# A change to a kernel

A Trainium2 kernel in raw Bass. Each change is traced through the code before it is run; then its result is given, and at the end why.

## The inputs

From the reference program:

~~~python
D_MODEL = 1024
BATCH = 1
SEQ = 512
DEPTH = 1
GLA_HEADS = 4
GLA_DK = 128
GLA_DV = 256
GLA_GATE_RANK = 16
GLA_TAU = 16.0
GLA_CHUNK = 64
NSA_HEADS = 8
NSA_GROUPS = 2
NSA_REP = NSA_HEADS // NSA_GROUPS
NSA_DH = 64
NSA_CMP_LEN = 32
NSA_CMP_STRIDE = 16
NSA_SLC_LEN = 64
NSA_N_SEL = 16
NSA_WINDOW = 512
NSA_Q_BLOCK = 128
D_FF = 2816
RMS_EPS = 1e-6
NEG = -1e30
GLA_QK_W = GLA_HEADS * GLA_DK
GLA_V_W = GLA_HEADS * GLA_DV
NSA_Q_W = NSA_HEADS * NSA_DH
NSA_KV_W = NSA_GROUPS * NSA_DH
NSA_GATE_W = NSA_HEADS * 3
IN_SPLITS = (GLA_QK_W, GLA_QK_W, GLA_V_W, GLA_V_W, GLA_GATE_RANK,
             NSA_Q_W, NSA_KV_W, NSA_KV_W, NSA_KV_W, NSA_KV_W, NSA_KV_W, NSA_KV_W,
             NSA_GATE_W, D_MODEL, D_MODEL)
IN_WIDTH = 4 * GLA_QK_W // 2 + 2 * GLA_V_W + GLA_GATE_RANK + NSA_Q_W + 6 * NSA_KV_W + NSA_GATE_W + 2 * D_MODEL
GRID_W = 64
D_MIX = D_MODEL
D_CONV = D_MIX // 2
D_ATTN = D_MIX - D_CONV
HEAD_DIM = 64
N_HEADS = D_ATTN // HEAD_DIM
CONV_WIDTH = 31
def setup_inputs(seed=0):
    out = dict(first_inputs(seed))
    for name, value in second_inputs(seed + 1).items():
        if name != "x":
            out[name + "_2"] = value
    return out
def setup_inputs(seed=0):
    import zlib
    import numpy as np
    out = dict(_drawn_inputs(seed))
    spreads = {}
    factors = {'nsa_cmp_pe_k': 8.0,
     'norm1_g_2': 8.0,
     'q_norm_g_2': 8.0,
     'k_norm_g_2': 8.0,
     'rpb_2': 8.0,
     'dw_bias_2': 20.001,
     'conv_ln_g_2': 29.197,
     'conv_ln_b_2': 31.276,
     'norm2_g_2': 5.865}
    for name, (base, spread) in spreads.items():
        noise = np.random.default_rng([zlib.crc32(name.encode()), seed]).standard_normal(out[name].shape)
        drawn = base * np.exp(spread * noise) if base else spread * noise
        out[name] = jnp.asarray(drawn.astype(out[name].dtype))
    for name, factor in factors.items():
        out[name] = (out[name] * factor).astype(out[name].dtype)
    return out
~~~

## The kernel

This version passes the check below. Parts that the changes do not touch are left out, as marked.

~~~python
from contextlib import ExitStack
import numpy as np
import concourse.bass as bass
from concourse import mybir
ALU = mybir.AluOpType
ACT = mybir.ActivationFunctionType
F32 = mybir.dt.float32
F32R = mybir.dt.float32r
I32 = mybir.dt.int32
AX = mybir.AxisListType
P = 128
S = 512
TT = S // P
D = 1024
KD = D // P
FF = 2816
KF = FF // P
EPS = 1e-6
NEG = -1e30
GH, DK, DV, RANK, TAU, CH = 4, 128, 256, 16, 16.0, 64
NCH = S // CH
NH, NG, DH = 8, 2, 64
NR = NH // NG
CL, CST = 32, 16
NCMP = (S - CL) // CST + 1
NCP = 32
GATE_ROW = 32
GW, GR, NAC = 64, 8, 16
# ... lines 29 to 35 left out
GV, GQ, GK, MISC = 0, 8, 12, 16
KCT, VCT, VST, VWT, KST, KWT, NQ, GRR = 17, 18, 19, 20, 21, 22, 23, 27
# ... lines 38 to 44 left out
NBANK = 4
class Phase:
    def __init__(self, name, nt, k, c0, t0, b0):
        self.name, self.nt, self.k, self.c0, self.t0, self.b0 = name, nt, k, c0, t0, b0
# ... lines 49 to 68 left out
PH, NCHUNK, NTILE, NBLOCK = plan()
# ... lines 70 to 124 left out
def grid_bias(rpb):
    out = np.full((QC, GR, 3, NH, KC, GR), NEG, np.float32)
    for pat, i in enumerate((0, 1, 3)):
        for c in range(QC):
            col = QC * i + c
            first = min(max(col - NAC // 2, 0), GW - NAC)
# ... lines 131 to 134 left out
def two_blocks_kernel(nc, A):
    with ExitStack() as ctx:
        def sb(name, shape, dt=F32, scope=ctx):
            return scope.enter_context(nc.sbuf_tensor(name, shape, dt))
        sems = {}
        def sem(name):
            if name not in sems:
                sems[name] = ctx.enter_context(nc.semaphore(name))
            return sems[name]
# ... lines 144 to 148 left out
        xT = sb("xT", [P, KD, S])
# ... lines 150 to 153 left out
        aL = sb("aL", [P, KD, S], F32R)
        sq = sb("sq", [P, 2, S])
# ... lines 156 to 164 stand in the diff
        vsS = sb("vsS", [P, TT, P], F32, sc1)
        vwS = sb("vwS", [P, TT, P], F32, sc1)
        gates = sb("gates", [P, TT, 3 * NH], F32, sc1)
# ... lines 168 to 174 stand in the diff
            w1v = sb("w1v", [P, CL, DH], F32, early)
        kin = [kin_[:, i] for i in range(2)]
        with ExitStack() as gla:
            bT = sb("bT", [P, GH, S], F32, gla)
# ... lines 179 to 184 left out
            st = sb("st", [P, NCH - 1, DV], F32, gla)
# ... lines 186 to 192 stand in the diff
            cmx = sb("cmx", [P, TT, NG], F32, nsa)
            nmx = sb("nmx", [P, 2, 2, NG], F32, nsa)
            rsum = sb("rsum", [P, 2, 2, NG], F32, nsa)
# ... lines 196 to 206 stand in the diff
        sc1.close()
        with ExitStack() as ffn:
            fH = sb("fH", [P, KF, S], F32R, ffn)
            fL = sb("fL", [P, KF, S], F32R, ffn)
# ... lines 211 to 234 left out
        B = [ctx.enter_context(nc.psum_tensor(f"bank{i}", [P, S], F32)) for i in range(8)]
# ... lines 236 to 251 left out
        PER_R = len(WINDOWS)
        NSTEPS = [(r, j) for r in range(NR) for j in range(PER_R)]
# ... lines 254 to 273 left out
        def upd_bank(c):
            half = (c // 2) % 2
            return (B[6], B[7], B[4], B[2])[2 * (c // 4) + c % 2][:, half * DV:(half + 1) * DV]
        ALPHA_BANK = (4, 5, 4, 6)
        R_UNITS = (5, 3, 5, 3)
# ... lines 279 to 281 left out
        M_DONE = (1, 2, 4, 5)
# ... lines 283 to 288 stand in the diff
        def in1_bank(t):
            return {4: 6, 5: 7, 6: 5, 7: 4}.get(t, t % NBANK)
        def gu1_bank(t):
            return {4: 6, 5: 7, 6: 5, 7: 4}.get(t, (PH["gu1"].t0 + t) % NBANK)
        block = ctx.enter_context(nc.Block())
        @block.sync
        def _(sp):
            def load(c_slot, c_wait, block0):
                if c_wait is not None:
                    sp.wait_ge(sem("w_lo"), c_wait)
                sp.dma_start(raw[:, c_slot, :], A["w"][:, bass.ds(block0 * P, CW)])\
                    .then_inc(sem(f"w_landed{c_slot}"), 16)
            def grid_bias(n):
                sp.dma_start(bmk[:, n // 2, (n % 2) * 4:(n % 2) * 4 + 4, :], A["bias"][:, n // 2, (n % 2) * 4:(n % 2) * 4 + 4, :])\
                    .then_inc(sem("bias_landed"), 16)
# ... lines 304 to 318 stand in the diff
                if p.name == "in2":
                    for j in range(p.nt):
                        load((p.c0 + j) % 2, p.c0 + j - 1, p.b0 + j * CB)
                        if j == 3:
                            sp.wait_ge(sem("ffn1_done"), 1)
# ... lines 324 to 333 left out
            for kt in range(KD):
                sp.wait_ge(sem("bank_free"), NBANK + PH["dn2"].t0 + kt + 1)
# ... lines 336 to 338 left out
        def _(pool):
# ... lines 340 to 360 left out
            def linked(ins):
                nonlocal links
                links += 1
# ... lines 364 to 371 stand in the diff
                linked(pool.tensor_tensor(rs, rs, t, ALU.mult))
            def head_gated(h):
# ... lines 374 to 380 stand in the diff
            for h in range(GH):
                low((m + 2 * h) % 2, m + 2 * h + 1)
                head_gated(h)
                if h < GH - 1:
                    low((m + 2 * h + 1) % 2, m + 2 * h + 2)
                    head_root(h + 1)
            pool.wait_ge(sem("gla_fin"), 2 * GH)
# ... lines 388 to 392 left out
            def add_taps(t, n):
                for u in range(t, t + n):
                    pool.wait_ge(sem("conv_mul"), u + 1)
                    pool.wait_ge(sem("conv_add"), u + 1)
                    pool.tensor_tensor(yT[:, 3, :], yT[:, 3, :], tmp[:, u % 2, :], ALU.add)\
                        .then_inc(sem("conv_add"), 1)
# ... lines 399 to 404 left out
        def _(act):
# ... lines 406 to 426 left out
            def gemm(p, evict=None, mid=None, sums=None):
                def body(it, tiles, base, last=False, mid=None):
                    q = 0
                    for t in range(tiles):
                        while q < p.last_chunk(t):
                            if sums is not None and q == p.last_chunk(t) - 1:
                                act.wait_ge(sem("chunk_done"), it * p.nc4 + (p.c0 + q + 1))
                                square(sums * KD + t, lambda: B[(p.t0 + t) % NBANK][:], it)
                            ahead(p, base * p.nc4 // 4 + q, it, last)
                            q += 1
                        if mid is not None and t < 2:
                            mid[t]()
                        if evict is not None:
                            evict(it, base + t)
                n4 = p.nt // 4
                if mid is not None:
                    body(0, 4, 0, mid=mid)
                    with act.Fori(1, n4) as it:
                        body(it, 4, 0)
                elif p.name == PHASES[-1][0]:
                    with act.Fori(0, n4 - 1) as it:
                        body(it, 4, 0)
                    body(n4 - 1, 4, 0, True)
                else:
                    with act.Fori(0, n4) as it:
                        body(it, 4, 0)
                if p.nt % 4:
                    body(0, p.nt % 4, n4 * 4)
            def square(n, src, it=0, wait=None):
# ... lines 456 to 459 left out
                act.activation(sq[:, n % 2, :], src(), ACT.Square).then_inc(sem("sq_ready"), 1)
            def rsqrt(n, bank, width, summed, r=nr[:], guess=None):
                act.wait_ge(*summed)
                act.activation(r, bank, ACT.Ln, scale=1.0 / width, bias=vec("eps")).then_inc(sem("ln_ready"), 1)
                act.wait_ge(sem("ln_ready"), n)
                act.activation(r if guess is None else guess, r, ACT.Exp, scale=-0.5).then_inc(sem("nr_ready"), 1)
            def high_of_x(use, gain, ready=None, norm=None, beside=False, kts=range(KD)):
                for kt in kts:
# ... lines 468 to 471 left out
                    if beside:
                        square(norm * KD + kt, lambda: xT[:, kt, :])
                for kt in range(KD if norm is not None and not beside else 0):
                    square(norm * KD + kt, lambda: xT[:, kt, :])
            def load_constants(part):
# ... lines 477 to 487 stand in the diff
                    if n >= 2:
                        act.wait_ge(sem("sq_used"), n - 1)
                    act.activation(B[6 + n % 2][:], xT[:, n, :], ACT.Square).then_inc(sem("sq_ready"), 1)
            act.wait_ge(sem("first_landed"), 16)
            act.activation(wH[:, 0, 0:HALF], raw[:, 0, 0:HALF], ACT.Copy).then_inc(sem("first_hi"), 1)
# ... lines 493 to 495 left out
            act.activation(wH[:, 0, HALF:CW], raw[:, 0, HALF:CW], ACT.Copy).then_inc(sem("w_hi"), 1)
# ... lines 497 to 504 left out
            def group(p, base, tiles=4):
                for q in range(tiles * p.nc4 // 4):
                    ahead(p, base * p.nc4 // 4 + q)
# ... lines 508 to 514 left out
            rsqrt(1, B[4][:], D, (sem("sum_ready"), 1))
# ... lines 516 to 519 left out
            for j in range(4):
# ... lines 521 to 523 left out
                if j == 2:
                    act.dma_start(w1k[:], A["w1k"].rearrange("p (l o) -> p l o", o=DH)).then_inc(sem("small_landed"), 16)
                if j == 3:
                    act.dma_start(w1v[:], A["w1v"].rearrange("p (l o) -> p l o", o=DH)).then_inc(sem("small_landed"), 16)
# ... lines 528 to 534 left out
            group(p, 12)
            act.wait_ge(sem("cmp_hid"), 1)
# ... lines 537 to 542 stand in the diff
                    act.wait_ge(sem("b_ready"), h - 1)
                lnb = tmp[:, h % 2, :]
                act.activation(lnb, B[ALPHA_BANK[h]][:], ACT.Abs, bias=vec("b_alpha", h)).then_inc(sem("la_act"), 1)
                act.wait_ge(sem("la_act"), 3 * h + 1)
                act.activation(lnb, lnb, ACT.Exp, scale=-1.0).then_inc(sem("la_act"), 1)
                act.wait_ge(sem("la_act"), 3 * h + 2)
# ... lines 549 to 559 stand in the diff
                bh = bT[:, bass.ds(h, 1), :]
                act.wait_ge(sem("gla_head"), h + 1)
                act.activation(qe[:], bh, ACT.Exp, scale=1 / TAU).then_inc(sem("gla_exp"), 1)
                act.activation(ke[:], bh, ACT.Exp, scale=-1 / TAU).then_inc(sem("gla_exp"), 1)
                act.activation(dec[:], bT[:, bass.ds(h, 1), CH - 1::CH], ACT.Exp, scale=1 / TAU)\
                    .then_inc(sem("gla_exp"), 1)
                act.activation(tmp[:], pj[:, bass.ds(h * 2 + GV, 2), :], ACT.Copy).then_inc(sem("gla_v"), 1)
                act.wait_ge(sem("gla_dif"), h + 1)
                act.activation(kd[:], kd[:], ACT.Exp, scale=1 / TAU).then_inc(sem("gla_exp"), 1)
# ... lines 569 to 576 left out
                for e in range(2):
                    act.wait_ge(sem("gla_o"), h * 2 + (e + 1))
# ... lines 579 to 591 stand in the diff
                if n >= 2:
                    act.wait_ge(sem("r_silu"), n - 1)
                act.activation(tmp[:, n % 2, :], pj[:, GRR + n, :], ACT.Tanh, scale=0.5).then_inc(sem("r_tanh"), 1)
# ... lines 595 to 645 left out
            def gate_and_split():
                gate(sgn, 2 * KD)
                act.wait_ge(sem("nsa_out"), NR)
                for kt in range(KD // 2):
                    act.activation(onH[:, kt, :], pj[:, NQ + kt, :], ACT.Copy).then_inc(sem("on_hi"), 1)
# ... lines 651 to 658 left out
            rsqrt(2, narrow(B[4]), D, (sem("sum_ready"), 2), root, narrow(B[5]))
# ... lines 660 to 662 left out
            ahead(PH["gu1"], 1)
            high_of_x("h2", "g_ffn_pre", "res1", None, kts=range(6, KD))
            for kt in range(KD):
# ... lines 666 to 679 stand in the diff
                    act.preload_act_table_set("silu_and_others")
                    ahead(p, 0, 1)
                    silu(0, 0)
                    high_f(0, 0)
                    silu(0, 1)
                    ahead(p, 1, 1)
                    high_f(0, 1)
                    ahead(p, 2, 1)
                    silu(1, 0)
                    high_f(1, 0)
                    silu(1, 1)
                    ahead(p, 3, 1)
                    high_f(1, 1)
                else:
                    ahead(p, 0)
                    ahead(p, 1)
                    rsqrt(*norm)
                    ahead(p, 2)
                    silu(0, 0)
                    high_f(0, 0)
                    silu(0, 1)
                    ahead(p, 3)
                    high_f(0, 1)
                with act.Fori(2 if by_k else 1, p.nt // 4) as it:
                    for j in range(2):
                        ahead(p, 2 * j, it)
# ... lines 706 to 712 stand in the diff
            high_of_x("h3", "g_norm1", "res2", 4, True)
            p = PH["in2"]
            w = PV_AT["dw"] + 3 * TAPS
            def evicted(t):
                act.wait_ge(sem("bank_free"), NBANK + p.t0 + t + 1)
# ... lines 718 to 721 left out
            def square_of_head(kind, pp):
                if pp:
                    act.wait_ge(sem("qk_sum"), pp)
                else:
                    act.wait_ge(sem("sum_ready"), 5)
                act.activation(sq[:, "qk".index(kind), :], pk[:, slot_of(kind, pp), :], ACT.Square).then_inc(sem("qk_sq"), 1)
# ... lines 728 to 759 left out
                    act.wait_ge(sem("conv_add"), u)
# ... lines 761 to 770 left out
            rsqrt(5, B[6][:], D, (sem("sum_ready"), 5), nr[:], B[5][:])
# ... lines 772 to 815 left out
            rsqrt(6, narrow(B[7]), S, (sem("sum_ready"), 7), root)
# ... lines 817 to 852 left out
            def square_and_high(t):
                square(n5 + 4 + t, lambda: xT[:, t, :], wait=(sem("bank_free"), NBANK + q.t0 + t + 1))
                if t == 4:
                    act.wait_ge(sem("out2_conv"), 1)
                act.activation(aH[:, (t + 4) % KD, :], xT[:, t, :], ACT.Copy, scale=vec("g_norm2", t)).then_inc(sem("h4_hi"), 1)
# ... lines 858 to 864 left out
            for t in range(4, KD - 1):
# ... lines 866 to 872 stand in the diff
            def tile_products(p, it, base, tiles, H, L, first=None, mid=None, turn=0, after=None, order=None, alone=None, idle=False):
                for t in range(tiles):
                    if mid is not None and t == 2:
                        mid()
                    if not idle:
                        pe.wait_ge(sem("bank_free"), it * 4 + (p.t0 + base + t + 1))
# ... lines 879 to 898 left out
            def gemm(p, H=aH, L=aL, first=None, mid=None, turn=0):
                n4 = p.nt // 4
                if first is not None:
                    tile_products(p, 0, 0, 4, H, L, first, mid, turn)
                with pe.Fori(0 if first is None else 1, n4) as it:
                    tile_products(p, it, 0, 4, H, L, turn=turn)
                if p.nt % 4:
                    tile_products(p, 0, n4 * 4, p.nt % 4, H, L)
# ... lines 907 to 930 left out
                token_sums(bank, sq[:, (used - 1) % 2, :], False, True).then_inc(sem("sum_ready"), 1)
# ... lines 932 to 941 left out
                pe.matmul(bank[:], ones, ssum[:], start=True, stop=True).then_inc(sem("sum_ready"), 1)
# ... lines 943 to 947 left out
            def group(g, tiles=4, **kw):
                tile_products(p, 0, 4 * g, tiles, aH, aL, **kw)
# ... lines 950 to 986 left out
            pe.wait_ge(sem("small_landed"), 16 * 5)
            pe.wait_ge(sem("kin_ready"), 4)
# ... lines 989 to 998 left out
            pe.wait_ge(sem("v_S"), 2)
# ... lines 1000 to 1012 left out
            pe.wait_ge(sem("cmp_out"), 1 + NG)
# ... lines 1014 to 1018 left out
            with pe.Fori(0, GH) as h:
                at = [0]
                def gate_products():
                    n = R_UNITS[at[0]]
                    first = sum(R_UNITS[:at[0]])
# ... lines 1024 to 1026 left out
                pe.wait_ge(sem("gla_head"), h + 1)
# ... lines 1028 to 1061 left out
                    mm.then_inc(sem("gla_o"), 1)
                gate_products()
# ... lines 1064 to 1070 stand in the diff
            def gate_products(n):
                for u in range(done[0], done[0] + n):
                    mm = beside(PH["mgn"], u // (4 * KD), 4, MBANK, (u % (4 * KD),), 1)
# ... lines 1074 to 1096 stand in the diff
                    if r:
                        pe.wait_ge(sem("nsa_pTS"), r * T_OF_R)
# ... lines 1099 to 1111 left out
            def values(r, j):
# ... lines 1113 to 1120 left out
                for n, (br, i, kt) in enumerate(key_blocks(j)):
                    for g in range(NG):
                        mm = pe.matmul(out[rows[g], i * P:(i + 1) * P], vv[br][:, kt, rows[g]], pT[:, g, n * P:(n + 1) * P],
                                       start=False, stop=(br == 1 and kt == i), skip_group_check=True)
                mm.then_inc(sem("nsa_pv"), 1)
# ... lines 1126 to 1132 stand in the diff
                        pe.wait_ge(sem("gla_head"), GH + 1)
                    gate_products((M_LAST if NSTEPS[s][0] == NR - 1 else M_UNITS)[NSTEPS[s][1]])
                elif s == len(NSTEPS):
# ... lines 1136 to 1151 left out
            for k in range(KD):
# ... lines 1153 to 1157 left out
                for t in range(4):
                    if k == 0:
                        pe.wait_ge(sem("bank_free"), p.t0 + t + 1)
# ... lines 1161 to 1167 left out
            for t in range(4, 8):
                if t == 6:
                    pe.wait_ge(sem("bank_free"), NBANK + p.t0 + 1)
                tile_products(p, 0, t, 1, aH, aL, alone=B[gu1_bank(t)], idle=True,
# ... lines 1172 to 1178 stand in the diff
            idle_products(2)
            p = PH["in2"]
            def add_up(k):
                pe.wait_ge(sem("sq_ready"), 4 * KD + k + 1)
                pe.matmul(B[6][:], ones, sq[:, k % 2, :], start=(k == 0), stop=(k == KD - 1),
                          skip_group_check=True).then_inc(sem("sq_used" if k < KD - 1 else "sum_ready"), 1)
# ... lines 1185 to 1227 left out
            def scores(s, between=None):
                pp, i = s // TT, s % TT
                if i == 0:
                    pe.wait_ge(sem("qk_normed"), 2 * (pp + 1))
                pe.wait_ge(sem("na_max"), 2 * s)
                for hf in range(2):
                    out = B[2][:, hf * GR * KC:(hf + 1) * GR * KC] if between else B[2 + hf][:, 0:GR * KC]
                    pe.matmul(out, pk[heads[hf], slot_of("q", pp), i * P:(i + 1) * P],
                              pk[heads[hf], slot_of("k", pp), KEY_BASE[i] * GR:(KEY_BASE[i] + KC) * GR],
                              start=True, stop=True, skip_group_check=True).then_inc(sem("na_s"), 1)
                    if between and hf == 0:
                        between()
                        pe.wait_ge(sem("na_s"), 2 * s + 1)
# ... lines 1241 to 1311 left out
                        pe.matmul(B[7][:], ones, ssum[:], start=True, stop=True).then_inc(sem("sum_ready"), 1)
# ... lines 1313 to 1324 left out
            for n, (t, k) in enumerate(OUT2):
# ... lines 1326 to 1336 left out
                    token_sums(B[7], ssum, True, True).then_inc(sem("sum_ready"), 1)
# ... lines 1338 to 1367 left out
                H, L = (aH[:, k, :], aL[:, k, :]) if k < 4 else (mH[:, k - 4, :], mL[:, k - 4, :])
# ... lines 1369 to 1381 left out
                    mm.then_inc(sem("out2_tile"), 1)
# ... lines 1383 to 1389 stand in the diff
            def link(ins):
                chain[0] += 1
                ins.then_inc(sem("dve_link"), 1)
# ... lines 1393 to 1399 stand in the diff
                dve.wait_ge(sem("nr_ready"), n)
# ... lines 1401 to 1403 left out
            def clear_sum(n):
                if n:
                    dve.wait_ge(sem("sum_ready"), n)
                link(dve.memset(ssum[:], 0.0))
            def add_square(n, it=0):
                dve.wait_ge(sem("sq_ready"), it * 4 + (n + 1))
                dve.wait_ge(sem("sq_used"), it * 4 + n)
                dve.tensor_tensor(ssum[:], ssum[:], sq[:, n % 2, :], ALU.add).then_inc(sem("sq_used"), 1)
            def norm(n, bank, guess=nr):
# ... lines 1413 to 1477 left out
            def group(g, tiles=4):
                for t in range(4 * g, 4 * g + tiles):
                    dve.wait_ge(sem("chunk_done"), p.c0 + t + 1)
                    slot = t + IN1_FIRST if t < IN1_EARLY else t - IN1_EARLY
                    dve.tensor_tensor(pj[:, slot, :], B[(p.t0 + t) % NBANK][:], nr[:], ALU.mult)\
                        .then_inc(sem("bank_free"), 1)
# ... lines 1484 to 1487 left out
            for i, (tile, pe_name) in enumerate(((KCT, "pe_k"), (VCT, "pe_v"))):
                for a in range(CL // CST):
# ... lines 1490 to 1492 left out
                    dve.tensor_tensor(kin[i][:, a * CST:(a + 1) * CST, :], src, pos, ALU.add).then_inc(sem("kin_ready"), 1)
            group(2)
            dve.wait_ge(sem("v_T"), 2)
            dve.tensor_copy(vsS[:], B[4][:].rearrange("p (t c) -> p t c", t=TT)).then_inc(sem("v_S"), 1)
            dve.tensor_copy(vwS[:], B[5][:].rearrange("p (t c) -> p t c", t=TT)).then_inc(sem("v_S"), 1)
            group(3)
            dve.wait_ge(sem("ct_landed"), 48)
            def log_gate(h):
                dve.wait_ge(sem("la_act"), 3 * h + 3)
                link(dve.tensor_scalar(bT[:, h, :], B[ALPHA_BANK[h]][:], vec("b_alpha", h), 0.0, ALU.add, ALU.min))
                link(dve.tensor_tensor(bT[:, h, :], bT[:, h, :], tmp[:, h % 2, :], ALU.subtract))
                dve.tensor_tensor_scan(bT[:, h, :], cst("reset"), bT[:, h, :], 0.0, ALU.mult, ALU.add)\
                    .then_inc(sem("b_ready"), 1)
            log_gate(0)
# ... lines 1507 to 1512 stand in the diff
            dve.tensor_copy(kcT[:, 0:NCMP], B[6][:, 0:NCMP]).then_inc(sem("cmp_out"), 1)
            for g in range(NG):
                dve.tensor_copy(vcS[g * NCP:g * NCP + NCMP, g * DH:(g + 1) * DH], B[(7, 5)[g]][0:NCMP, 0:DH])\
                    .then_inc(sem("cmp_out"), 1)
            group(5)
# ... lines 1518 to 1523 stand in the diff
            def beside(p, it, per, t, bank, first):
                dve.wait_ge(sem("chunk_done"), it * per + (p.c0 + t + 1))
                dve.tensor_tensor(pj[:, bass.ds(it * per + (first + t), 1), :], bank[:].unsqueeze(1), nr[:].unsqueeze(1), ALU.mult)\
# ... lines 1527 to 1529 left out
            with dve.Fori(0, GH) as h:
# ... lines 1531 to 1537 left out
                dve.tensor_tensor(ke[:], pj[:, bass.ds(h + GK, 1), :], ke[:], ALU.mult).then_inc(sem("gla_qk"), 1)
                dve.wait_ge(sem("gla_exp"), h * 4 + 4)
                dve.tensor_tensor(kd[:], pj[:, bass.ds(h + GK, 1), :], kd[:], ALU.mult).then_inc(sem("gla_qk"), 1)
# ... lines 1541 to 1556 left out
                dve.tensor_scalar(pj[:, bass.ds(h + GQ, 1), :], B[0][:].unsqueeze(1), vec("gla_g", 0), None, ALU.mult)
                dve.tensor_scalar(pj[:, bass.ds(h + GK, 1), :], B[1][:].unsqueeze(1), vec("gla_g", 1), None, ALU.mult).then_inc(sem("gla_raw"), 1)
                gate_tile(h, 1)
                dve.wait_ge(sem("gla_ms"), h + 1)
# ... lines 1561 to 1566 stand in the diff
            dve.tensor_tensor(gcmp, gcmp, maskc[:, :, :, 0:1].to_broadcast([P, TT, NG, NR]), ALU.mult).then_inc(sem("gates_valid"), 1)
            def compressed(r):
                for g in range(NG):
                    dve.wait_ge(sem("nsa_s"), r * PER_R * NG + g + 1)
# ... lines 1571 to 1590 left out
            def masked_max(r, j):
# ... lines 1592 to 1594 left out
                for g in range(NG):
                    dve.wait_ge(sem("nsa_s"), (r * PER_R + j) * NG + g + 1)
                    for u, (_, i, cols) in enumerate(windows(j)):
                        dve.tensor_tensor_reduce(out=pS[:, k % 2, g, cols], in0=B[SBANK[g]][:, cols], in1=biasg[g][:, S - (i + 1) * P:S],
                                                 scale=-2.0 ** -r, scalar=3e38, op0=ALU.add, op1=ALU.min,
# ... lines 1600 to 1617 left out
            def gate_out(r, t):
                if r * 4 + t == KD:
                    dve.wait_ge(sem("gla_fin"), 2 * GH)
                beside(PH["mgn"], r, 4, t, B[MBANK[t % 2]], 0)
            for s, (r, j) in enumerate(NSTEPS):
# ... lines 1623 to 1630 left out
                if s:
                    copied(*NSTEPS[s - 1])
                if j == 0:
# ... lines 1634 to 1639 stand in the diff
                        .then_inc(sem("r_silu"), 1)
            copied(*NSTEPS[-1])
            dve.wait_ge(sem("gla_fin"), 2 * GH)
# ... lines 1643 to 1673 left out
            def residual_and_low(src, gain, name, use, next_gain, spread, lows_last=False):
                dve.wait_ge(sem("root_spread"), spread)
                for kt in range(KD):
# ... lines 1677 to 1679 left out
                    dve.tensor_tensor(xT[:, kt, :], xT[:, kt, :], tmp[:, kt % 2, :], ALU.add).then_inc(sem(name), 1)
# ... lines 1681 to 1684 left out
            token_root(2, B[4], D, narrow(B[5]))
            residual_and_low(zT, "g_mix_post", "res1", "h2", "g_ffn_pre", 1)
            clear_sum(2)
# ... lines 1688 to 1718 stand in the diff
            residual_and_low(z2T, "g_ffn_post", "res2", "h3", "g_norm1", 2, True)
            dve.wait_ge(sem("res2"), KD)
            dve.sem_inc(sem("ffn1_done"), 1)
            norm(5, B[6], B[5])
            dve.sem_inc(sem("sq_used"), 1)
            p = PH["in2"]
            steps = [0]
            def out_of_psum(t):
# ... lines 1727 to 1730 left out
                if kind in "ag":
                    dve.tensor_tensor(dst, bank, nr[:], ALU.mult).then_inc(sem("bank_free"), 1)
# ... lines 1733 to 1761 left out
            def masked_max(s):
# ... lines 1763 to 1767 left out
                for hf in range(2):
# ... lines 1769 to 1771 left out
                    dve.tensor_tensor_reduce(out=p2[:, s % 3, hf, :], in0=src, in1=bmk[:, (0, 1, 1, 2)[i], 2 * pp + hf, :],
                                             scale=-1.0, scalar=3e38, op0=ALU.add, op1=ALU.min, accum_out=nm2[:, s, hf:hf + 1])\
# ... lines 1774 to 1824 left out
                    dve.wait_ge(sem("sum_ready"), 4)
# ... lines 1826 to 1834 left out
                    dve.wait_ge(sem("conv_add"), TAPS + 1)
# ... lines 1836 to 1840 left out
            dve.wait_ge(sem("sum_ready"), 6)
# ... lines 1842 to 1904 left out
            def add_attended(t):
# ... lines 1906 to 1909 left out
                dve.tensor_tensor(xT[:, t, :], B[OUT2_BANK[t]][:], xT[:, t, :], ALU.add).then_inc(sem("bank_free"), 1)
            def low_of_out(t):
                dve.wait_ge(sem("h4_hi"), t + 1)
                a = (t + 4) % KD
                dve.scalar_tensor_tensor(aL[:, a, :], xT[:, t, :], vec("g_norm2", t), aH[:, a, :].bitcast(F32),
                                         ALU.mult, ALU.subtract).then_inc(sem("h4_lo"), 1)
# ... lines 1916 to 1925 left out
            add_attended(KD - 1)
# ... lines 1927 to 1933 stand in the diff
                dve.tensor_tensor(xT[:, t, :], B[(p.t0 + t) % NBANK][:], xT[:, t, :], ALU.add).then_inc(sem("bank_free"), 1)
def lay_out(inputs):
# ... lines 1936 to 1956 left out
    gu1 = blocks(pairs(f["w_ffn_gate"], f["w_ffn_up"]))
# ... lines 1958 to 1964 left out
    def cols(v):
# ... lines 1966 to 1997 left out
~~~

## The check

Each version is built for the chip and then run in the instruction-level simulator with its race detector on. The run must end, and the outputs must be finite and agree with the reference within bounds. A version can fail by a data race, a semaphore race, a deadlock, NaN or inf, wrong values, a read of memory that it has not written, or a refusal by the build. The simulator fills memory that was never written with NaN and refuses most reads of bytes that still belong to an earlier tile. The race detector takes semaphore waits and drains, with what follows from them, as order. Queue order serves between TensorE's matmuls and transposes, except in the row-tile case below; on another engine it does not order a compute instruction's write after an earlier compute instruction's read, whatever the distance. It also counts as data races, when nothing orders them, two engines on one PSUM bank and 32-partition quadrant, reads included; two matmuls from different row tiles of one tiling mode into one bank and quadrant; and two Pool instructions in which different Q7 cores both read or both write the same 16 partitions, the cores being counted from each operand's start partition. A wait on an engine's compute instruction covers its earlier compute instructions. Most reads of SBUF or PSUM bytes last written under another tensor's name are refused, padding included.

## Change 1, to the kernel above

~~~diff
--- before.py
+++ after.py
@@ -156,9 +156,14 @@
         tmp = sb("tmp", [P, 2, S])
         nx = sb("nx", [P, S])
         nr = sb("nr", [P, S])
+        with ExitStack() as over:
+            keys_too = sb("keys_too", [P, S], F32R, over)
         nt_ = sb("nt_", [P, S])
         ssum = sb("ssum", [P, S])
         sc1 = ExitStack()
+        with ExitStack() as over:
+            sb("under_keys", [P, MISC, S], F32, over)
+            keys = sb("keys", [P, KWT + 1 - MISC, S], F32R, over)
         pj = sb("pj", [P, 35, S], F32, sc1)
         kcT = sb("kcT", [P, NCP], F32, sc1)
         vcS = sb("vcS", [NG * NCP, P], F32, sc1)
@@ -168,7 +173,8 @@
         hid = sb("hid", [P, 2, NCMP], F32, sc1)
         w2k = sb("w2k", [P, DH], F32, sc1)
         w2v = sb("w2v", [P, DH], F32, sc1)
-        wa2 = sb("wa2", [RANK, GH * DK], F32, sc1)
+        spare = sb("spare", [P, S], F32, sc1)
+        wa2 = spare[0:RANK, :]
         with ExitStack() as early:
             kin_ = sb("kin", [P, 2, CL, NCMP], F32, early)
             w1k = sb("w1k", [P, CL, DH], F32, early)
@@ -186,7 +192,7 @@
             dec = sb("dec", [P, NCH], F32, gla)
         with ExitStack() as nsa:
             sb("bT_kept", [P, GH, S], F32, nsa)
-            qst = sb("qst", [P, 2, S], F32, nsa)
+            qst = sb("qst", [P, 2, NG, S], F32R, nsa)
             pS = sb("pS", [P, 2, NG, S], F32, nsa)
             pT = sb("pT", [P, NG, S], F32, nsa)
             scS = sb("scS", [P, TT, NG, NCP], F32, nsa)
@@ -196,11 +202,12 @@
             gsc = sb("gsc", [P, 2, 2, NG], F32, nsa)
             csum = sb("csum", [P, TT, NG], F32, nsa)
             cgsc = sb("cgsc", [P, TT, NG], F32, nsa)
+            kcx = sb("kcx", [P, NG, 2, NCP], F32R, nsa)
         with ExitStack() as mrg:
             sb("to_a_row_too", [P, 64], F32, mrg)
             onH = sb("onH", [P, KD // 2, S], F32R, mrg)
             onL = sb("onL", [P, KD // 2, S], F32R, mrg)
-        rs4 = pj[:, KCT:KCT + GH, :]
+        rs4 = [sq[:, 0, :], sq[:, 1, :], ssum[:], spare[:]]
         sg = pj[:, 0:KD, :]
         sgn = pj[:, KD:2 * KD, :]
         zT = pj[:, KD:2 * KD, :]
@@ -283,6 +290,12 @@
         OG_ROOM = KD - sum(M_DRAIN)
         MBANK = (1, 7)
         SBANK, TBANK, OBANK = (2, 3), (0, 4), (5, 6)
+        def over_slot(n):
+            return keys[:, n - MISC, :]
+        KX = {(0, 0, 0): over_slot(KCT), (0, 1, 0): over_slot(VCT), (0, 1, 1): over_slot(VST), (0, 0, 1): over_slot(KST),
+              (1, 0, 0): over_slot(VWT), (1, 1, 0): keys_too[:], (1, 1, 1): over_slot(MISC), (1, 0, 1): over_slot(KWT)}
+        KSRC = (pj[:, KST, :], pj[:, KWT, :])
+        group_rows = [slice(g * DH, (g + 1) * DH) for g in range(NG)]
         P_OF_R = (PER_R - 1) * NG
         T_OF_R = P_OF_R + 1
         HALF = CW // 2
@@ -304,15 +317,16 @@
             for p in PH.values():
                 n4 = p.nt // 4
                 if p.c0 == 0:
-                    def x_tile(kt):
-                        sp.dma_start(xT[:, kt, :], A["x"][kt * P:(kt + 1) * P, :]).then_inc(sem(f"x_landed{kt}"), 16)
-                    x_tile(0)
+                    def x_tiles(kt, n):
+                        sp.dma_start(xT[:, kt:kt + n, :], A["x"][kt * P:(kt + n) * P, :].rearrange("(a p) s -> p a s", p=P))\
+                            .then_inc(sem(f"x_landed{kt}"), 16)
+                    x_tiles(0, 1)
                     sp.dma_start(raw[:, 0, 0:HALF], A["w"][:, 0:HALF]).then_inc(sem("first_landed"), 16)
-                    x_tile(1)
+                    x_tiles(1, 1)
                     sp.dma_start(raw[:, 0, HALF:CW], A["w"][:, HALF:CW]).then_inc(sem("w_landed0"), 16)
                     load(1, None, p.starts4[1])
-                    for kt in range(2, KD):
-                        x_tile(kt)
+                    for kt in range(2, KD, 2):
+                        x_tiles(kt, 2)
                     sp.dma_start(ct[:, 0:2 * P], A["ct"][:, 0:2 * P]).then_inc(sem("ones_landed"), 16)
                     for j in range(2, 4):
                         load(j % 2, j - 1, p.starts4[j])
@@ -364,8 +378,8 @@
                 ins.then_inc(sem("pool_link"), 1)
                 pool.wait_ge(sem("pool_link"), links)
             def head_root(h):
-                pool.wait_ge(sem("gla_rs"), 2)
-                rs, t = rs4[:, h, :], nx[:]
+                pool.wait_ge(sem("gla_rs"), GH + h + 1)
+                rs, t = rs4[h], nx[:]
                 linked(pool.tensor_tensor(t, rs, rs, ALU.mult))
                 linked(pool.tensor_tensor(t, t, bT[:, h, :], ALU.mult))
                 linked(pool.tensor_scalar(t, t, -0.25, 0.75, ALU.mult, ALU.add))
@@ -374,7 +388,7 @@
                 for e in range(2):
                     o = pj[:, GQ + h if e == 0 else GK + h, :]
                     r_ = pj[:, GRR + 2 * h + e, :]
-                    linked(pool.tensor_tensor(o, o, rs4[:, h, :], ALU.mult))
+                    linked(pool.tensor_tensor(o, o, rs4[h], ALU.mult))
                     pool.wait_ge(sem("r_silu"), 2 * h + e + 1)
                     pool.tensor_tensor(r_, o, r_, ALU.mult).then_inc(sem("gla_fin"), 1)
             head_root(0)
@@ -477,11 +491,11 @@
                 a, b = ((2 * P + (NCT - 2 * P) * (part + u) // 3) for u in range(2))
                 act.dma_start(ct[:, a:b], A["ct"][:, a:b]).then_inc(sem("ct_landed"), 16)
             def load_compression():
-                act.dma_start(wa2[:], A["wa2"]).then_inc(sem("small_landed"), 16)
+                act.dma_start(wa2, A["wa2"]).then_inc(sem("small_landed"), 16)
                 for name, dst in (("w2k", w2k), ("w2v", w2v)):
                     act.dma_start(dst[:], A[name]).then_inc(sem("small_landed"), 16)
             def high_of_first(kt):
-                act.wait_ge(sem(f"x_landed{kt}"), 16)
+                act.wait_ge(sem(f"x_landed{kt if kt < 2 else kt // 2 * 2}"), 16)
                 act.activation(aH[:, kt, :], xT[:, kt, :], ACT.Copy, scale=vec("g_mix_pre", kt)).then_inc(sem("h1_hi"), 1)
             def squares_of_x(a, b):
                 for n in range(a, b):
@@ -537,6 +551,10 @@
             for i in range(2):
                 act.activation(hid[:, i, :], B[7][:, i * 64:i * 64 + NCMP], ACT.Silu).then_inc(sem("hid_ready"), 1)
             act.preload_act_table_set("natural_log_exp_and_others")
+            def high_of_keys(br):
+                for g, rows in enumerate(group_rows):
+                    for half in (rows, group_rows[1 - g]):
+                        act.activation(KX[br, g, 0][half], KSRC[br][rows], ACT.Copy).then_inc(sem("keys_hi"), 1)
             def log_gate(h):
                 act.wait_ge(sem("alpha_z"), h + 1)
                 if h >= 2:
@@ -549,11 +567,17 @@
                 act.activation(lnb, lnb, ACT.Ln, bias=1.0).then_inc(sem("la_act"), 1)
             log_gate(0)
             log_gate(1)
-            group(p, 16)
+            group(p, 16, 2)
+            act.wait_ge(sem("kin_ready"), 4)
+            act.wait_ge(sem("v_S"), 2)
+            high_of_keys(0)
+            group(p, 18, 2)
             group(p, 20)
             log_gate(2)
             log_gate(3)
-            group(p, 24, 3)
+            group(p, 24, 1)
+            high_of_keys(1)
+            group(p, 25, 2)
             act.wait_ge(sem("bank_free"), NBANK + PH["r"].t0)
             act.wait_ge(sem("b_ready"), GH)
             with act.Fori(0, GH) as h:
@@ -579,13 +603,17 @@
                     act.activation(sq[:, e, :], B[e][:], ACT.Square).then_inc(sem("gla_sq"), 1)
                 ahead_beside(PH["r"], 1, h, 2)
             def queries(r):
-                act.activation(qst[:, r % 2, :], pj[:, NQ + r, :], ACT.Copy, scale=DH ** -0.5 * 2.0 ** r).then_inc(sem("nsa_q"), 1)
+                for g, rows in enumerate(group_rows):
+                    act.activation(qst[rows, r % 2, g, :], pj[rows, NQ + r, :], ACT.Copy, scale=DH ** -0.5 * 2.0 ** r)\
+                        .then_inc(sem("nsa_qhi"), 1)
             queries(0)
             def root_of_heads():
                 act.wait_ge(sem("gla_head"), GH + 1)
-                act.activation(rs4, bT[:], ACT.Ln).then_inc(sem("gla_rs"), 1)
-                act.wait_ge(sem("gla_rs"), 1)
-                act.activation(rs4, rs4, ACT.Exp, scale=-0.5).then_inc(sem("gla_rs"), 1)
+                for h in range(GH):
+                    act.activation(rs4[h], bT[:, h, :], ACT.Ln).then_inc(sem("gla_rs"), 1)
+                for h in range(GH):
+                    act.wait_ge(sem("gla_rs"), h + 1)
+                    act.activation(rs4[h], rs4[h], ACT.Exp, scale=-0.5).then_inc(sem("gla_rs"), 1)
                 act.preload_act_table_set("exp_and_others")
             def tanh_of_r(n):
                 act.wait_ge(sem("bank_free"), NBANK + PH["mgn"].t0)
@@ -666,14 +694,14 @@
                 square(2 * KD + kt, lambda: xT[:, kt, :])
                 if kt == 1:
                     ahead(PH["gu1"], 2)
-            def swiglu(p, tag, norm, by_k=False):
+            def swiglu(p, before, norm, by_k=False):
                 def silu(it, j):
-                    act.wait_ge(sem(tag + "_gate"), it * 2 + (j + 1))
-                    act.activation(sq[:, j, :], sq[:, j, :], ACT.Silu).then_inc(sem(tag + "_silu"), 1)
+                    act.wait_ge(sem("ff_gate"), it * 2 + (before + j + 1))
+                    act.activation(sq[:, j, :], sq[:, j, :], ACT.Silu).then_inc(sem("ff_silu"), 1)
                 def high_f(it, j):
-                    act.wait_ge(sem(tag + "_f"), it * 2 + (j + 1))
+                    act.wait_ge(sem("ff_f"), it * 2 + (before + j + 1))
                     act.activation(fH[:, bass.ds(it * 2 + j, 1), :], tmp[:, j, :].unsqueeze(1), ACT.Copy)\
-                        .then_inc(sem(tag + "_fH"), 1)
+                        .then_inc(sem("ff_fH"), 1)
                 if by_k:
                     ahead(p, 3)
                     rsqrt(*norm)
@@ -706,7 +734,7 @@
                         silu(it, j)
                         ahead(p, 2 * j + 1, it)
                         high_f(it, j)
-            swiglu(PH["gu1"], "ff1", (3, B[5][:], D, (sem("sum_ready"), 3), nr[:], B[4][:]), True)
+            swiglu(PH["gu1"], 0, (3, B[5][:], D, (sem("sum_ready"), 3), nr[:], B[4][:]), True)
             act.preload_act_table_set("natural_log_exp_and_others")
             gemm(PH["dn1"], sums=3)
             rsqrt(4, narrow(B[4]), D, (sem("sum_ready"), 4), root, narrow(B[5]))
@@ -866,7 +894,7 @@
                 square_and_high(t)
             ahead(q, 7)
             square_and_high(KD - 1)
-            swiglu(PH["gu2"], "ff2", (7, B[4][:], D, (sem("sum_ready"), 8), nr[:], B[5][:]))
+            swiglu(PH["gu2"], KF, (7, B[4][:], D, (sem("sum_ready"), 8), nr[:], B[5][:]))
             gemm(PH["dn2"])
         @block.tensor
         def _(pe):
@@ -1064,7 +1092,6 @@
                 pe.wait_ge(sem("gla_sq"), h * 2 + 2)
                 pe.matmul(B[4][:], ones, sq[:, 0, :], start=True, stop=False)
                 pe.matmul(B[4][:], ones, sq[:, 1, :], start=False, stop=True).then_inc(sem("gla_ms"), 1)
-            kT = (pj[:, KST, :], pj[:, KWT, :])
             vv = (vsS, vwS)
             rows = [slice(g * DH, (g + 1) * DH) for g in range(NG)]
             done = [0]
@@ -1074,23 +1101,27 @@
                     if u == 4 * KD * NR - sum(M_DRAIN) - 1:
                         mm.then_inc(sem("og_room"), 1)
                 done[0] += n
-            def scores(r, j):
+            def scores(s, r, j):
                 if j == 0:
-                    pe.wait_ge(sem("nsa_q"), r + 1)
+                    pe.wait_ge(sem("nsa_qlo"), (r + 1) * NG)
+                if s == 0:
+                    pe.wait_ge(sem("keys_c"), 8)
+                    pe.wait_ge(sem("keys_lo"), 8)
                 if r + j:
                     pe.wait_ge(sem("nsa_max"), maxima_before(r, j))
                 if j == 0:
-                    for i in range(TT):
-                        for g in range(NG):
-                            mm = pe.matmul(B[SBANK[g]][:, i * NCP:(i + 1) * NCP], qst[rows[g], r % 2, i * P:(i + 1) * P],
-                                           kcT[rows[g], :], start=True, stop=True)
-                            if i == TT - 1:
-                                mm.then_inc(sem("nsa_s"), 1)
+                    for g in range(NG):
+                        for i in range(TT):
+                            for part in range(2):
+                                mm = pe.matmul(B[SBANK[g]][:, i * NCP:(i + 1) * NCP], qst[:, r % 2, g, i * P:(i + 1) * P],
+                                               kcx[:, g, part, :], start=(part == 0), stop=(part == 1))
+                        mm.then_inc(sem("nsa_s"), 1)
                     return
                 for g in range(NG):
                     for br, i, cols in windows(j):
-                        mm = pe.matmul(B[SBANK[g]][:, cols], qst[rows[g], r % 2, i * P:(i + 1) * P],
-                                       kT[br][rows[g], 0:(i + 1) * P], start=True, stop=True)
+                        for part in range(2):
+                            mm = pe.matmul(B[SBANK[g]][:, cols], qst[:, r % 2, g, i * P:(i + 1) * P],
+                                           KX[br, g, part][:, 0:(i + 1) * P], start=(part == 0), stop=(part == 1))
                     mm.then_inc(sem("nsa_s"), 1)
             def turned(r, j):
                 if j == 0:
@@ -1126,7 +1157,7 @@
             pe.wait_ge(sem("bank_free"), NBANK + PH["mgn"].t0)
             for s in range(len(NSTEPS) + 2):
                 if s < len(NSTEPS):
-                    scores(*NSTEPS[s])
+                    scores(s, *NSTEPS[s])
                     if s == 0:
                         pe.wait_ge(sem("gla_raw"), GH)
                     if s == 1:
@@ -1172,7 +1203,7 @@
                               after=(lambda k: total(3 * KD, B[5]) if k == 6 else None) if t == 4 else None)
             with pe.Fori(2, p.nt // 4) as it:
                 tile_products(p, it, 0, 4, aH, aL)
-            gemm(PH["dn1"], fH, fL, first=("ff1_fL", 2))
+            gemm(PH["dn1"], fH, fL, first=("ff_fL", 2))
             total_with_last(4 * KD, B[4])
             idle_products(1)
             spread_root(2, B[5])
@@ -1383,7 +1414,7 @@
                 elif (t, k) == (7, 3):
                     mm.then_inc(sem("out2_conv"), 1)
             gemm(PH["gu2"], first="h4_lo", mid=lambda: total(5 * KD + 4 + KD, B[4]), turn=4)
-            gemm(PH["dn2"], fH, fL, first=("ff2_fL", 2))
+            gemm(PH["dn2"], fH, fL, first=("ff_fL", KF + 2))
         @block.vector
         def _(dve):
             chain = [0]
@@ -1393,7 +1424,7 @@
                 dve.wait_ge(sem("dve_link"), chain[0])
             dve.memset(tmp[:, 0, :], 0.0).then_inc(sem("zeros"), 1)
             dve.memset(nr[:, 0:1], 0.0).then_inc(sem("bank_free"), NBANK)
-            for name, n in (("gla_head", 1), ("conv_add", 2), ("ff1_fL", 2), ("ff2_fL", 2)):
+            for name, n in (("gla_head", 1), ("conv_add", 2), ("ff_fL", 2)):
                 dve.sem_inc(sem(name), n)
             def newton(n, guess=nr):
                 r, x, t = nr[:], nx[:], nt_[:]
@@ -1507,6 +1538,16 @@
             log_gate(1)
             dve.memset(attnT[:], 0.0).then_inc(sem("attn_zero"), 1)
             group(4)
+            def low_of_keys(br):
+                for g in (1, 0):
+                    rows, other = group_rows[g], group_rows[1 - g]
+                    dve.wait_ge(sem("keys_hi"), 4 * br + 4)
+                    for half in (other, rows):
+                        dve.tensor_tensor(KX[br, g, 1][half], KSRC[br][rows], KX[br, g, 0][rows].bitcast(F32), ALU.subtract)\
+                            .then_inc(sem("keys_lo"), 1)
+                        if half is other:
+                            dve.wait_ge(sem("keys_lo"), 4 * br + 2 * (1 - g) + 1)
+            low_of_keys(0)
             link(dve.memset(kcT[:], 0.0))
             link(dve.memset(vcS[:], 0.0))
             dve.wait_ge(sem("cmp_kv"), 1)
@@ -1518,6 +1559,7 @@
             log_gate(2)
             log_gate(3)
             group(6, 3)
+            low_of_keys(1)
             dve.wait_ge(sem("bank_free"), NBANK + PH["r"].t0)
             dve.wait_ge(sem("b_ready"), GH)
             dve.wait_ge(sem("attn_zero"), 1)
@@ -1561,6 +1603,19 @@
                 dve.tensor_scalar(bT[:, bass.ds(h, 1), :], B[4][:], 1.0 / DV, EPS, ALU.mult, ALU.add)\
                     .then_inc(sem("gla_head"), 1)
             dve.wait_ge(sem("gla_head"), GH + 1)
+            dve.wait_ge(sem("cmp_out"), 1)
+            for g, rows in enumerate(group_rows):
+                for n, half in enumerate((rows, group_rows[1 - g])):
+                    dve.tensor_copy(kcx[half, g, 0, :], kcT[rows, :]).then_inc(sem("keys_c"), 1)
+                dve.wait_ge(sem("keys_c"), 4 * g + 2)
+                for half in (rows, group_rows[1 - g]):
+                    dve.tensor_tensor(kcx[half, g, 1, :], kcT[rows, :], kcx[rows, g, 0, :].bitcast(F32), ALU.subtract).then_inc(sem("keys_c"), 1)
+            def low_of_queries(r):
+                for g, rows in enumerate(group_rows):
+                    dve.wait_ge(sem("nsa_qhi"), r * NG + g + 1)
+                    dve.scalar_tensor_tensor(qst[group_rows[1 - g], r % 2, g, :], pj[rows, NQ + r, :], DH ** -0.5 * 2.0 ** r,
+                                             qst[rows, r % 2, g, :].bitcast(F32), ALU.mult, ALU.subtract).then_inc(sem("nsa_qlo"), 1)
+            low_of_queries(0)
             dve.wait_ge(sem("gates_ready"), 1)
             gview = gates[:].rearrange("p i (g r b) -> p r b i g", g=NG, r=NR)
             gcmp = gates[:].rearrange("p i (g r b) -> p b i g r", g=NG, r=NR)[:, 0]
@@ -1634,6 +1689,8 @@
                     compressed_over_sums(r)
                 else:
                     gate_over_sum(r, j)
+                if j == 4 and r < NR - 1:
+                    low_of_queries(r + 1)
                 for n in SILU_AT.get(s, ()):
                     dve.wait_ge(sem("r_tanh"), n + 1)
                     dve.scalar_tensor_tensor(pj[:, GRR + n, :], tmp[:, n % 2, :], 1.0, pj[:, GRR + n, :], ALU.add, ALU.mult)\
@@ -1688,31 +1745,31 @@
             for kt in range(KD):
                 add_square(2 * KD + kt)
             norm(3, B[5], B[4])
-            def swiglu_pair(p, tag, it, j, gate_bank, up_bank, gate_done, up_done):
+            def swiglu_pair(p, before, it, j, gate_bank, up_bank, gate_done, up_done):
                 dve.wait_ge(sem("chunk_done"), it * 4 + (p.c0 + gate_done))
-                dve.wait_ge(sem(tag + "_fL"), it * 2 + (j + 1))
+                dve.wait_ge(sem("ff_fL"), it * 2 + (before + j + 1))
                 dve.tensor_tensor(sq[:, j, :], gate_bank[:], nr[:], ALU.mult).then_inc(sem("bank_free"), 1)
                 dve.wait_ge(sem("bank_free"), it * 4 + (NBANK + p.t0 + 2 * j + 1))
-                dve.sem_inc(sem(tag + "_gate"), 1)
+                dve.sem_inc(sem("ff_gate"), 1)
                 dve.wait_ge(sem("chunk_done"), it * 4 + (p.c0 + up_done))
                 dve.tensor_tensor(tmp[:, j, :], up_bank[:], nr[:], ALU.mult).then_inc(sem("bank_free"), 1)
                 dve.wait_ge(sem("bank_free"), it * 4 + (NBANK + p.t0 + 2 * j + 2))
-                dve.wait_ge(sem(tag + "_silu"), it * 2 + (j + 1))
-                dve.tensor_tensor(tmp[:, j, :], tmp[:, j, :], sq[:, j, :], ALU.mult).then_inc(sem(tag + "_f"), 1)
-                dve.wait_ge(sem(tag + "_fH"), it * 2 + (j + 1))
+                dve.wait_ge(sem("ff_silu"), it * 2 + (before + j + 1))
+                dve.tensor_tensor(tmp[:, j, :], tmp[:, j, :], sq[:, j, :], ALU.mult).then_inc(sem("ff_f"), 1)
+                dve.wait_ge(sem("ff_fH"), it * 2 + (before + j + 1))
                 dve.tensor_tensor(fL[:, bass.ds(it * 2 + j, 1), :], tmp[:, j, :].unsqueeze(1),
                                   fH[:, bass.ds(it * 2 + j, 1), :].bitcast(F32), ALU.subtract)\
-                    .then_inc(sem(tag + "_fL"), 1)
-            def swiglu(p, tag, first=0):
+                    .then_inc(sem("ff_fL"), 1)
+            def swiglu(p, before, first=0):
                 with dve.Fori(first, p.nt // 4) as it:
                     for j in range(2):
-                        swiglu_pair(p, tag, it, j, B[(p.t0 + 2 * j) % NBANK], B[(p.t0 + 2 * j + 1) % NBANK], 2 * j + 1, 2 * j + 2)
+                        swiglu_pair(p, before, it, j, B[(p.t0 + 2 * j) % NBANK], B[(p.t0 + 2 * j + 1) % NBANK], 2 * j + 1, 2 * j + 2)
             p = PH["gu1"]
             for j in range(2):
-                swiglu_pair(p, "ff1", 0, j, B[gu1_bank(2 * j)], B[gu1_bank(2 * j + 1)], 4, 4)
+                swiglu_pair(p, 0, 0, j, B[gu1_bank(2 * j)], B[gu1_bank(2 * j + 1)], 4, 4)
             for j in range(2):
-                swiglu_pair(p, "ff1", 1, j, B[gu1_bank(2 * j + 4)], B[gu1_bank(2 * j + 5)], 2 * j + 1, 2 * j + 2)
-            swiglu(p, "ff1", 2)
+                swiglu_pair(p, 0, 1, j, B[gu1_bank(2 * j + 4)], B[gu1_bank(2 * j + 5)], 2 * j + 1, 2 * j + 2)
+            swiglu(p, 0, 2)
             clear_sum(3)
             copy_and_square(PH["dn1"], z2T, 3)
             token_root(4, B[4], D, narrow(B[5]))
@@ -1927,7 +1984,7 @@
             low_of_out(KD - 1)
             add_square(5 * KD + 4 + KD - 1)
             norm(7, B[4], B[5])
-            swiglu(PH["gu2"], "ff2")
+            swiglu(PH["gu2"], KF)
             p = PH["dn2"]
             for t in range(KD):
                 dve.wait_ge(sem("chunk_done"), p.c0 + (t // 4) * p.nc4 + p.last_chunk(t % 4))
~~~

### Trace

1. The hunks, in the diff's order:
 - Allocation: `keys_too` lies over `nt_`; `keys` (7 slots, F32R) lies over `pj` slots 16 to 22; `spare` holds `wa2`; `qst` gains a group axis; `kcx` is new; `rs4` becomes `sq`, `ssum` and `spare`.
 - Tables: `KX`, `KSRC`, `group_rows`.
 - Sync: x tiles 2 to 7 load in pairs on `x_landed2/4/6`.
 - Pool: `gla_rs` waits per head.
 - ScalarE: `high_of_keys`, two-part `queries`, per-head roots, `ff_*` names.
 - TensorE: scores over 128 rows, with two parts per output, in B[2] and B[3].
 - VectorE: `low_of_keys`, `kcx`, `low_of_queries`, `ff_*` counts.

2. Overlays. `under_keys` takes MISC = 16 slots, and `keys` has KWT+1-MISC = 7, so `over_slot(n)` sits on `pj` slot n, for n from 16 to 22. 23 slots fit inside 35. `keys_too` has the size of `nt_` and its address. High and low parts are written under `keys` or `keys_too` and read by TensorE under those names. The sources in slots 21 and 22 are read under `pj`, the name that wrote them.

3. Loads. kt = 2 and 3 wait on `x_landed2`, 4 and 5 on `x_landed4`, 6 and 7 on `x_landed6`. `kt // 2 * 2` gives these. Each pair is one DMA that increments by 16, with the partition in dim 0. Closed.

4. `rs4`. The ScalarE logs bring `gla_rs` to 4, waiting h+1 before each exponential; the exponentials bring it to 5 through 8. Pool waits GH+h+1: 5 for head 0, 8 for head 3. `sq` was last read by TensorE's sums, whose `gla_ms` precedes the `gla_head` = GH+1 on which ScalarE waits. `wa2` is in `spare[0:16]`, read for the alpha products before the heads are done. Closed by `act.wait_ge(sem("gla_head"), GH + 1)`.

5. Key high parts, branch 0. ScalarE writes slot 17 for g=0 and slot 18 for g=1, both halves. Slots 17 and 18 were read for `kin`; `kin_ready` >= 4 covers that. `v_S` >= 2 covers the transposes of the value slots 19 and 20. Four increments bring `keys_hi` to 4, and branch 1 brings it to 8. The DVE waits 4*br+4 = 4 or 8, which match.

6. Key low parts on VectorE, branch 0, by instruction. `for g in (1, 0)`, with `group_rows` 0:64 and 64:128:
 - I1: g=1, half 0:64. Writes slot 19 rows 0:64, reads `pj` slot 21 rows 64:128, `keys_lo` becomes 1. Then waits `keys_lo` >= 0+2*0+1 = 1.
 - I2: g=1, half 64:128. Writes slot 19 rows 64:128, reads `pj` slot 21 rows 64:128, `keys_lo` becomes 2. `if half is other` is false, so no wait follows.
 - The g=0 trip waits `keys_hi` >= 4, already met by ScalarE.
 - I3: g=0, half `other` = 64:128. Writes `KX[0, 0, 1]` = slot 21 rows 64:128, reads slot 21 rows 0:64, `keys_lo` becomes 3. Then waits >= 3.
 - I4: writes slot 21 rows 0:64 in place.

7. Does anything order I3's write after I2's read of slot 21, rows 64:128, 2048 bytes in each partition? The `keys_lo` >= 1 wait stands before I2 and covers only I1. The `keys_hi` wait is on increments that ScalarE made without regard to I2. The `keys_lo` >= 3 wait stands after I3. No `link` lies between. The stated detector does not take queue order on VectorE as ordering a write after an earlier read. The Trainium skill's VectorE page likewise says that the flush after an op is not a data-visibility fence, though its measurements concern reads after writes. The pair stays open.

8. Branch 1 repeats it: I2 reads `pj` slot 22 rows 64:128, and I3 writes `KX[1, 0, 1]` = slot 22 rows 64:128. The waits are for 5 and 7, whereas I2 brings the count to 6. Same gap. By contrast I3's read of rows 0:64 before I4's write is closed by the wait for 3.

9. Compressed keys. Per g, two copies then two subtractions; `keys_c` reaches 4 after g=0 and 8 after g=1. The waits for 2 and 6 precede the subtractions, and TensorE waits 8. Inputs of each subtraction share the start partition. All of `kcx` is written before its reads.

10. Queries. ScalarE writes rows g of `qst[., r%2, g]`, VectorE the other half, so all 128 partitions are filled; `nsa_qhi` rises by 2 per r, and VectorE waits r*2+g+1. TensorE waits `nsa_qlo` >= 2(r+1), i.e. 2 at first and 8 last. The high keys in both halves meet high and low queries; the low keys add the rest, so the product is right. Whether the later `queries` calls wait for old readers lies in lines left out.

11. FF counts. `ff_fL` starts at 2; 22 increments in the first block give 24. The second block's first wait is KF+1 = 23, then 24; TensorE's base becomes KF+2 = 24. `ff_gate`, `ff_silu` and `ff_f` have base 22. These agree with the former separate semaphores.

12. Weighing. Steps 2 to 5 and 9 to 11 find no other failure in printed lines; release of slot 16 by the gate reads is in left-out lines. The fault in steps 6 to 8 is present on every schedule, since no semaphore edge joins the second g=1 subtraction to the first g=0 write. The forecast is that the race detector reports slot 21 in the first `low_of_keys` call, before any output is compared.

Verdict before the run: it fails with a data race (chance of passing: 14 in 100).

### Result

The version failed with a data race.

~~~text
RaceCondition: Single-core race (core 0)
WRITE(keys) without proper synchronization with prior op READ(pj) which is DVE instruction #57, but this WRITE is only synchronized with DVE instructions through #56.
Prior Instruction I-8552 : DVE TensorTensor wait:S[keys_lo]>=1 out=[dt.float32r@keys_set+230912:[[3584, 64], [1, 512]]] in=[dt.float32@pj_set+1157632:[[17920, 64], [1, 512]], dt.float32@keys_set+230400:[[3584, 64], [1, 512]]] op=AluOpType.subtract  update:S[keys_lo]++1
Current Instruction I-8554 : DVE TensorTensor wait:S[keys_hi]>=4 out=[dt.float32r@keys_set+231936:[[3584, 64], [1, 512]]] in=[dt.float32@pj_set+10752:[[17920, 64], [1, 512]], dt.float32@keys_set+512:[[3584, 64], [1, 512]]] op=AluOpType.subtract  update:S[keys_lo]++1
~~~

## Trying a fix

Steps 6 to 8 found it. I-8552 is I2, reading `pj` at 1157632 (slot 21, partition 64); I-8554 is I3, writing `keys` at 231936, the same bytes. Waiting for `keys_lo` 2, and 6 in branch 1, before each g=0 trip orders both pairs.

~~~diff
--- before.py
+++ after.py
@@ -1543,4 +1543,5 @@
                     rows, other = group_rows[g], group_rows[1 - g]
                     dve.wait_ge(sem("keys_hi"), 4 * br + 4)
+                    dve.wait_ge(sem("keys_lo"), 4 * br + 2 * (1 - g))
                     for half in (other, rows):
                         dve.tensor_tensor(KX[br, g, 1][half], KSRC[br][rows], KX[br, g, 0][rows].bitcast(F32), ALU.subtract)\
~~~

The new waits are for 0 and 2 in branch 0 and for 4 and 6 in branch 1. Each count comes only from earlier VectorE subtractions, so none can deadlock, and the waits for 2 and 6 cover I2 before I3 writes. No increment or address changes. The remaining risk is a fault hidden behind this one: the release of slot 16 before `low_of_keys(1)`, or the reuse of `qst`, both of which rest on left-out lines. A pass is more likely than not. Chance of passing: 77 in 100.

The patched version passed the check.

The pass confirms the cause for branch 0 and shows that nothing hidden behind it fails the check; the patched version was not run on a chip. The patch cures the fault for the check. The wait for 6 closes the twin pair on slot 22, though no run tested it alone. The added waits for 0 and 4 at g=1 are not needed for either overwrite. The older waits for 1 and 5 order only I1's read of the same rows before I3's write, and the waits for 2 and 6 now cover that read too. No part of the change is given up.

## Why change 1 failed

The deciding rule is the one stated with the check: queue order on VectorE does not order a write after an earlier read. Before the change no VectorE instruction wrote over slot 21 or 22 beside such a read, because TensorE read the keys straight from `pj`.

A chip is probably unharmed (not run). In the Trainium skill's VectorE model, an instruction whose inputs start in another quadrant than the last SBUF read is held until earlier ones finish. I3's inputs start at partition 0 and I2's at 64.

On a chip. Only the checker objects to this; by the code and the pages no harm to the result on a chip follows (not run).

The trace in hindsight. The forecast was right. Steps 6 and 7 decided it: they named this pair, the wait for 1 before the read and the wait for 3 after the write. Their counts hold on a recount, as do step 8's 5, 6 and 7 for branch 1. That second gap, on slot 22, is not in the message; the patched version's wait for 6 closes it. Step 4 on the last reads of `sq` and `wa2`, step 5 on slots 17 to 20, step 10 on later `queries` and step 12 on slot 16 rested partly on left-out lines. The patched version leaves those lines unchanged and passes, which settles the doubts for the simulator only. Step 7 did not apply the held-instruction model to the pair.

To carry over. When a loop on one engine other than TensorE writes results over its own source, under the same name or through an overlaid tensor, list the last read of each half of the source. Check that something orders that read before the overwriting instruction, across the loop's trip boundary too: a semaphore wait on the read's increment or on that of a later compute instruction of the same engine, a drain, or what follows from such waits and drains.
